# A change to a kernel

A Trainium2 kernel in raw Bass. Each change is traced through the code before it is run; then its result is given, and at the end why.

## The inputs

From the reference program:

~~~python
D_MODEL = 1024
BATCH = 1
SEQ = 512
DEPTH = 2
N_MIXERS = 2
SSM_GROUP = 16
SSM_GROUPS = D_MODEL // SSM_GROUP
SSM_STATE = 64
CONV_WIDTH = 3
FFN_HIDDEN = ((8 * D_MODEL + 3 * 256 - 1) // (3 * 256)) * 256
N_SSM_LAYERS = (DEPTH + 1) // 2
N_CONV_LAYERS = DEPTH // 2
RMS_EPS = 1e-6
DT_MIN = 1e-3
DT_MAX = 1e-1
N_ATTN_LAYERS = (DEPTH + 1) // 2
N_HGRN_LAYERS = DEPTH // 2
ATTN_HEAD_DIM = 64
ATTN_HEADS = D_MODEL // ATTN_HEAD_DIM
DILATED_PATTERNS = ((128, 1), (512, 4), (2048, 16))
N_GROUPS = len(DILATED_PATTERNS)
ROPE_THETA = 10000.0
HGRN_EXPAND = 128
HGRN_HEADS = D_MODEL // HGRN_EXPAND
HGRN_DK = HGRN_EXPAND
HGRN_DV = D_MODEL // HGRN_HEADS
HGRN_CHUNK = 64
D_FF = 4 * D_MODEL
LN_EPS = 1e-5
DEEPNORM_ALPHA = (2 * DEPTH) ** 0.25
DEEPNORM_BETA = (8 * DEPTH) ** -0.25
F32 = jnp.float32
_drawn_inputs = setup_inputs
def setup_inputs(seed=0):
    out = dict(first_inputs(seed))
    for name, value in second_inputs(seed + 1).items():
        if name != "x":
            out[name + "_2"] = value
    return out
def setup_inputs(seed=0):
    import zlib
    import numpy as np
    out = dict(_drawn_inputs(seed))
    spreads = {}
    factors = {'norm1_g': 4.498,
     'norm2_g': 6.319,
     'b_ada': 2.91,
     'ssm_a_re': 64.0,
     'ssm_a_im': 47.384,
     'ssm_log_step': 55.64,
     'ssm_b_re': 64.0,
     'ssm_b_im': 64.0,
     'ssm_c_re': 64.0,
     'ssm_c_im': 64.0,
     'final_g': 2.819,
     'hgrn_norm_g_2': 24.077,
     'lb_logits_2': 8.0}
    for name, (base, spread) in spreads.items():
        noise = np.random.default_rng([zlib.crc32(name.encode()), seed]).standard_normal(out[name].shape)
        drawn = base * np.exp(spread * noise) if base else spread * noise
        out[name] = __import__('jax').numpy.asarray(drawn.astype(out[name].dtype))
    for name, factor in factors.items():
        out[name] = (out[name] * factor).astype(out[name].dtype)
    return out
~~~

## The kernel

This version passes the check below. Parts that the changes do not touch are left out, as marked.

~~~python
import itertools
import math
from contextlib import ExitStack
import numpy as np
from concourse import mybir
from concourse.alu_op_type import AluOpType as ALU
F32 = mybir.dt.float32
F32R = mybir.dt.float32r
BF16 = mybir.dt.bfloat16
I32 = mybir.dt.int32
ACT = mybir.ActivationFunctionType
AX = mybir.AxisListType
P = 128
D = 1024
T = 512
KT = D // P
# ... lines 17 to 20 left out
CL = 8
NC_S5 = T // CL
# ... lines 23 to 50 left out
def build(nc, xT, xU, cT, adaw, bada, norms, s5a, s5bc, s5d, wstream, convw, lnp, hgn, lbl,
          rot, masks, hmask, consts, jsel, gsel, out):
    with ExitStack() as ctx:
# ... lines 54 to 56 left out
        def sb(name, shape, dt=F32, c=ctx):
            return c.enter_context(nc.sbuf_tensor(name, shape, dt))
        X = sb("X", [P, KT, T])
        Gh = sb("Gh", [P, KT, T], F32R)
        Gl = sb("Gl", [P, KT, T], F32R)
        raw = sb("raw", [P, 2, HALF])
        cst = sb("cst", [P, 3 * P + 4])
        ident, ones_d, ones_h = cst[:, 0:P], cst[:, P:2 * P], cst[:, 2 * P:3 * P]
        MODS = sb("MODS", [P, 96])
        NRM = sb("NRM", [P, 5, KT])
        AM = sb("AM", [P, 4, KT])
        LNP = sb("LNP", [P, 8, KT])
        CW = sb("CW", [P, 3, KT])
        HG = sb("HG", [P, KT])
        LB = sb("LB", [P, 4, KT])
        S5D = sb("S5D", [P, KT])
        sq = sb("sq", [P, 2, T])
# ... lines 74 to 106 stand in the diff
        Xin = sb("Xin", [P, 2, 4, NC_S5 + 1], c=s5)
        Yi = sb("Yi", [P, 8, 4, 16], c=s5)
        yv = sb("yv", [P, T], c=s5)
        yg = sb("yg", [P, T], c=s5)
        s5.close()
        Hh = sb("Hh", [P, KT, T], F32R)
        Hl = sb("Hl", [P, KT, T], F32R)
# ... lines 114 to 132 left out
        QKT = ([QKb[x // 2][:, x % 2, :] for x in range(6)], [QK[:, x, :] for x in range(6)])
# ... lines 134 to 157 left out
        SS = sb("SS", [P, 7, P], c=hg)
# ... lines 159 to 192 left out
        class Order:
            def __init__(self, eng, s):
                self.eng, self.s, self.n = eng, s, 0
            def step(self, ins):
                ins.then_inc(self.s, 1)
                self.n += 1
            def sync(self):
                self.eng.wait_ge(self.s, self.n)
            def link(self, ins):
                self.step(ins)
                self.sync()
        s5_s = {n: sem("s5_" + n) for n in (
            "fir", "mods", "cact", "ab", "sel", "rn", "ru", "abu", "tab", "e", "f", "tr", "ftc", "kx", "kf", "inc",
            "xin", "inter", "yi", "y", "gh", "gl", "xr", "us", "xu", "u", "bb", "nc", "prm_a", "prm_v")}
# ... lines 207 to 242 left out
        hg_s = {n: sem("hg_" + n) for n in (
# ... lines 244 to 265 left out
            "r0",
            "on",
            "gh",
            "gl")}
# ... lines 270 to 282 stand in the diff
            for a in range(2):
                sp.dma_start(raw[:, a, :], adaw[a]).then_inc(raw_in[a], 16)
            sp.dma_start(XU[:, :, :], xU).then_inc(xu_in, 16)
            for a in range(2, N_ADA_S5):
# ... lines 287 to 327 left out
            sp.dma_start(out, X[:, :, :]).then_inc(out_done, 16)
            sp.wait_ge(out_done, 16)
        @block.tensor
        def _(pe):
            mm = nc.tensor.matmul
            def norm_sums(n, bank, ln):
                pe.wait_ge(nm_sa, 6 * n)
                mm(PS[:, bank, :], ones_d, SQA, start=True, stop=False)
                if ln is not None:
# ... lines 337 to 339 left out
                    mm(PS[:, bank + 1, :], ones_d, X[:, KT - 1, :], start=False, stop=True).then_inc(nm_mean, 1)
                pe.wait_ge(nm_sq, 8 * n + 8)
                mm(PS[:, bank, :], ones_d, sq[:, 1, :], start=False, stop=True).then_inc(nm_mm, 1)
            pe.wait_ge(consts_in, 160)
            for k in range(KT):
                pe.wait_ge(nm_sq, k + 1)
                mm(PS[:, 7, :], ones_d, sq[:, k % 2, :], start=k == 0, stop=k == KT - 1).then_inc(nm_mm, 1)
            pe.wait_ge(s5_s["ab"], 1)
            for g8 in range(8):
                last = mm(PS[:, 1, 16 * g8:16 * g8 + 16], GS[:, g8, :], AB_f[:, :, :].rearrange("p a t -> p (a t)"), start=True, stop=True)
            last.then_inc(s5_s["sel"], 1)
            pe.wait_ge(s5_s["rn"], 1)
            rr = Rn[0:1, :].rearrange("p (c j) -> p j c", j=CL)
            for j in range(CL):
# ... lines 354 to 383 stand in the diff
                for i in range(4):
                    for c in range(2):
                        for e in range(2):
# ... lines 387 to 399 stand in the diff
                for i in range(4):
# ... lines 401 to 418 stand in the diff
                    for e in range(2):
                        r = slice(64 * e, 64 * e + 64)
                        last = mm(yp[r, :, j], Yi[r, j, :, :].rearrange("p g h -> p (g h)"), ident[r, 64 * e:64 * e + 64],
                                  start=False, stop=j == CL - 1, skip_group_check=True)
# ... lines 423 to 454 left out
            def after_hidden(first):
                return lambda k: pe.wait_ge(hid_l, first + k + 1)
            def swiglu(p0, n, name):
                h0 = HID[name]
                p, done = p0, 0
                for ci, tiles in enumerate(DFF_CHUNKS0):
                    for j in range(tiles // 2):
                        first = ci == 0 and j == 0
# ... lines 463 to 471 left out
            def sq_relu(p0, n, name, ln):
                h0 = HID[name]
                for ci in range(4):
                    for j in range(4):
                        p = p0 + 4 * ci + j
                        first = ci == 0 and j == 0
                        if j < 2:
                            product(p, j % 2, KT, 4, Hh, Hl, by_k=first, ready=after_norm(n) if first else None, lead=6)
                        elif j == 3 and ci == 3:
                            last_product(p, n + 1, KT, ln)
                        else:
                            product(p, j % 2, KT, 4, Gh, Gl, by_k=j == 2, ready=after_hidden(h0 + 8 * ci) if j == 2 else None)
            def last_product(p, n, kt, ln=None):
                product(p, p % 2, kt, 4, Gh, Gl)
# ... lines 486 to 492 stand in the diff
            last_product(P_SSM + 3, 1, KT)
            swiglu(P_FFN_A, 1, "A")
            for j in range(8):
                product(P_CONV + j, (P_CONV + j) % 2, KT, 3, Hh, Hl, by_k=j == 0, ready=after_norm(2) if j == 0 else None)
            product(P_CONVO, P_CONVO % 2, KT, 4, Gh, Gl, by_k=True, ready=after_hidden(HID["CV"]))
# ... lines 498 to 653 left out
            for un in range(4):
# ... lines 655 to 687 left out
                for h in range(2):
# ... lines 689 to 700 left out
                    if h == 0:
                        pe.wait_ge(hg_s["sq"], g + 1)
                        mm(PS[:, 1, :], ones_h, sq[:, 0, :], start=True, stop=True).then_inc(hg_s["ms"], 1)
                pe.wait_ge(hg_s["sq"], 2 * un + 2)
                mm(PS[:, 5, :], ones_h, sq[:, 1, :], start=True, stop=True).then_inc(hg_s["ms"], 1)
            product(P_HGRNO, P_HGRNO % 2, KT, 4, Gh, Gl, by_k=True, ready=lambda k: pe.wait_ge(hg_s["gl"], k + 1))
# ... lines 707 to 709 left out
        def _(act):
            o = Order(act, a_ord)
            A = nc.scalar.activation
            def squares(n, ks=range(KT)):
                for k in ks:
# ... lines 715 to 722 left out
                    A(SQA if n and k == 0 else sq[:, k % 2, :], X[:, k, :], ACT.Square).then_inc(nm_sq, 1)
            def rsqrt_estimate(n):
                act.wait_ge(nm_v, n + 1)
                o.link(A(nv[:, 1, :], nv[:, 2, :], ACT.Ln))
                A(Rn[:, :], nv[:, 1, :], ACT.Exp, scale=-0.5).then_inc(nm_r0, 1)
            def split(p, widths):
                s = p % 2
                for h in range(2):
# ... lines 731 to 733 left out
                    nc.scalar.copy(w_high(p, h, widths[h]), raw[:, h, 0:widths[h]]).then_inc(split_h, 1)
# ... lines 735 to 737 left out
            def norm(n, shift=None):
# ... lines 739 to 743 left out
                for k in range(KT):
                    act.wait_ge(nm_t, 8 * (n - 1) + k + 1)
                    if shift is None:
                        nc.scalar.copy(by_class(Hh[:, k, :]), X[:, k, :].rearrange("p (n r) -> p n r", r=4)).then_inc(nm_h, 1)
                    else:
                        A(Hh[:, k, :], tmp[:, k % 4, :], ACT.Identity, bias=shift(k)).then_inc(nm_h, 1)
            act.wait_ge(consts_in, 160)
            A(c_act[:, :], c_act[:, :], ACT.Silu).then_inc(s5_s["cact"], 1)
            nc.scalar.mul(nC[:, :, :, :], BC[:, 2:4, :, :], -1.0).then_inc(s5_s["nc"], 1)
            act.wait_ge(s5_s["prm_v"], 1)
            A(prm[:, 10, :], prm[:, 9, :], ACT.Sin).then_inc(s5_s["prm_a"], 1)
            A(prm[:, 11, :], prm[:, 9, :], ACT.Sin, scale=0.5).then_inc(s5_s["prm_a"], 1)
            act.wait_ge(x_in, 16)
            squares(0)
            act.wait_ge(nm_v, 1)
# ... lines 759 to 768 stand in the diff
            def s5_u(t):
                act.wait_ge(s5_s["xr"], t + 1)
                A(u_s[:, t % 2, :], u_s[:, t % 2, :], ACT.Identity, bias=AB_f[:, 1, t:t + 1]).then_inc(s5_s["us"], 1)
            def s5_uu(t):
                act.wait_ge(s5_s["xu"], t + 1)
                for g in range(8):
                    last = A(U_s[:, t % 2, g, :], U_s[:, t % 2, g, :], ACT.Identity, scale=AB_U[:, g, t:t + 1], bias=AB_U[:, g, 8 + t:9 + t])
# ... lines 776 to 780 left out
            for t in range(KT):
# ... lines 782 to 786 left out
                nc.scalar.copy(Yi[:, :, :, :].rearrange("p j g h -> p g j h"),
                               PS[:, 5, :].rearrange("p (g j h) -> p g j h", g=4, j=8)).then_inc(s5_s["yi"], 1)
                if t + 1 < KT:
                    s5_u(t + 1)
# ... lines 791 to 800 stand in the diff
            act.wait_ge(s5_s["mods"], 1)
            for j in range(4):
                p = P_SSM + j
                ahead(p)
                if j == 0:
                    act.wait_ge(c2_in, 32)
                    A(c_act2[:, :], c_act2[:, :], ACT.Silu).then_inc(c2_act, 1)
                if j:
                    squares(1, range(2 * j - 2, 2 * j))
                for m in range(2):
# ... lines 811 to 813 left out
                    A(tmp[:, m, :], PS[:, 4 * (p % 2) + 2 + m, :], ACT.Sigmoid).then_inc(hid_t, 1)
# ... lines 815 to 821 left out
            def up_pair(p, func, g0, nt):
                ahead(p)
                for m in range(nt):
# ... lines 825 to 828 left out
                    A(tmp[:, t % 4, :], PS[:, 4 * (p % 2) + m, :], func).then_inc(hid_t, 1)
                hc[0] += nt
                act_free(hc[0])
                for m in range(nt):
                    t = hc[1] + m
                    act.wait_ge(hid_f, 8 + t + 1)
                    nc.scalar.copy(Gh[:, g0 + m, :], tmp[:, t % 4, :]).then_inc(hid_h, 1)
# ... lines 836 to 852 left out
            A(LB[:, 2, :], LB[:, 2, :], ACT.Sigmoid).then_inc(lb_done, 1)
            for j in range(8):
# ... lines 855 to 859 left out
                A(tmp[:, 2, :], PS[:, 4 * (p % 2) + 1, :], ACT.Identity).then_inc(hid_t, 1)
# ... lines 861 to 863 left out
                nc.scalar.copy(Gh[:, j, :], tmp[:, 3, :]).then_inc(hid_h, 1)
# ... lines 865 to 870 left out
            def attn_swap(un, i):
# ... lines 872 to 875 left out
                for a in range(4):
                    ins = nc.scalar.copy(swp[i % 2][32 * a:32 * a + 32, :], PS[32 * (a ^ 1):32 * (a ^ 1) + 32, attn_bank(un, i), :])
                ins.then_inc(at_s["swap"], 1)
            def attn_exp(un, r):
                for h in range(2):
                    act.wait_ge(at_s["max"], 8 * un + 2 * r + h + 1)
                    j = 2 * (r % 2) + h
                    A(Pr[h][:, :], Pr[h][:, :], ACT.Exp, bias=sm[:, 0, j:j + 1], scale=-1.0, accum_out=sm[:, 1, j:j + 1]).then_inc(at_s["p"], 1)
            def attn_pt(un, r):
                for h in range(2):
# ... lines 886 to 888 left out
                    nc.scalar.copy(PT[h][:, :], PS[:, 4 + h, :]).then_inc(at_s["ptc"], 1)
            def attn_v0t(un):
# ... lines 891 to 893 left out
                for f in range(2):
                    nc.scalar.copy(by_block(V0T, f), by_class2(PS[:, attn_bank(un, 6), :], f)).then_inc(at_s["v0t"], 1)
            def attn_v12(un, i):
# ... lines 897 to 899 left out
                nc.scalar.copy(V12[:, 2 * i - 14:2 * i - 12, :].rearrange("p r e -> p (r e)"), PS[:, attn_bank(un, i), :]).then_inc(at_s["v"], 1)
            def attn_v0(un):
                for i, lo, hi in ((9, 0, 4), (10, 4, 6)):
                    act.wait_ge(at_s["v0x"], 2 * un + i - 8)
                    nc.scalar.copy(V0[:, lo:hi, :].rearrange("p j e -> p (j e)"), PS[:, attn_bank(un, i), 0:(hi - lo) * P]).then_inc(at_s["v0"], 1)
            def split_half(p, h):
# ... lines 906 to 911 left out
                nc.scalar.copy(w_high(p, h, w), raw[:, h, 0:w]).then_inc(split_h, 1)
# ... lines 913 to 957 left out
            for un in range(4):
                p = P_HGRN + 2 * un
                ahead(p)
                if un:
                    act.wait_ge(hg_s["gl"], 2 * un)
                for h in range(2):
                    act.wait_ge(acc_ready, 4 * p + 1 + h)
                    A(Hf[h][:, :], PS[:, h, :], ACT.Sigmoid).then_inc(hg_s["sf"], 1)
                    A(Hemb[h][:, :], PS[:, h, :], ACT.Sigmoid, scale=-1.0).then_inc(hg_s["sf"], 1)
                for h in range(2):
                    act.wait_ge(hg_s["f"], 2 * un + h + 1)
                    A(Hf[h][:, :], Hf[h][:, :], ACT.Ln).then_inc(hg_s["ln"], 1)
                for h in range(2):
                    g = 2 * un + h
                    act.wait_ge(hg_s["b"], g + 1)
                    A(Heb[h][:, :], Hb[h][:, :], ACT.Exp).then_inc(hg_s["ex"], 1)
                    act.wait_ge(hg_s["k1"], g + 1)
                    A(Hemb[h][:, :], Hb[h][:, :], ACT.Exp, scale=-1.0).then_inc(hg_s["ex"], 1)
                    act.wait_ge(hg_s["bd"], g + 1)
                    A(Hf[h][:, :], Hf[h][:, :], ACT.Exp).then_inc(hg_s["ex"], 1)
                act.wait_ge(hg_s["ex"], 6 * un + 6)
                for h in range(2):
                    act.wait_ge(acc_ready, 4 * p + 3 + h)
                    A(Hb[h][:, :], PS[:, 2 + h, :], ACT.Sigmoid).then_inc(hg_s["sg"], 1)
                ahead(p + 1)
                act.wait_ge(acc_ready, 4 * (p + 2))
                nc.scalar.copy(HV[:, :, :], PS[:, 4:8, 0:256]).then_inc(hg_s["v"], 1)
                for h in range(2):
# ... lines 986 to 988 left out
                    nc.scalar.copy(HkT[h][:, :], PS[:, 4 * h + 1, :]).then_inc(hg_s["ktc"], 1)
                for h in range(2):
                    g = 2 * un + h
                    act.wait_ge(hg_s["o"], g + 1)
                    A(sq[:, h, :], PS[:, 4 * h, :], ACT.Square).then_inc(hg_s["sq"], 1)
                    nc.scalar.copy(Hkd[h][:, :], PS[:, 4 * h, :]).then_inc(hg_s["oc"], 1)
# ... lines 995 to 1000 left out
                for h in range(2):
                    A(Hr[h][:, :], Hln[h][:, :], ACT.Exp, scale=-0.5).then_inc(hg_s["r0"], 1)
                for h in range(2):
                    g = 2 * un + h
                    act.wait_ge(hg_s["on"], g + 1)
                    nc.scalar.copy(Gh[:, g, :], Hon[:, :]).then_inc(hg_s["gh"], 1)
# ... lines 1007 to 1014 left out
        def _(dve):
            o = Order(dve, v_ord)
            V_ = nc.vector
            TT, TS, STT = V_.tensor_tensor, V_.tensor_scalar, V_.scalar_tensor_tensor
            link, step, sync = o.link, o.step, o.sync
            def low(p, widths):
                s = p % 2
                for h in range(2):
                    dve.wait_ge(split_h, 2 * p + h + 1)
                    w = w_high(p, h, widths[h]).bitcast(F32)
                    TT(w_low(p, h, widths[h]), raw[:, h, 0:widths[h]], w, ALU.subtract).then_inc(split_l, 1)
# ... lines 1026 to 1034 left out
            def ada(a):
                dve.wait_ge(raw_in[a % 2], 16 * (a // 2 + 1))
                for m in range(2):
                    w = raw[:, a % 2, m * D:(m + 1) * D]
                    ins = STT(w, w, 1.0, c_act[:, :], ALU.mult, ALU.mult, accum_out=MODS[:, 2 * a + m:2 * a + m + 1])
                    if m:
                        ins.then_inc(ada_used, 1)
# ... lines 1042 to 1118 left out
            for i in range(9):
# ... lines 1120 to 1124 left out
                step(TT(pr[13], src[1], src[1], ALU.mult))
                link(TT(pr[14], src[0], src[1], ALU.mult))
                step(TT(dst[0], pr[12], pr[13], ALU.subtract))
# ... lines 1128 to 1131 left out
            link(V_.tensor_copy(RHO[:, :, :], pr[12].rearrange("p (i o) -> p i o", o=1).broadcast_to([P, 32, NC_S5])))
            step(V_.memset(RHO[:, :, 0:1], 0.0))
            step(V_.memset(CS[:, 0, :, 0:1], 1.0))
            step(V_.memset(Xin[:, :, :, 0:1], 0.0))
            link(V_.memset(CS[:, 1, :, 0:1], 0.0))
            for k in range(6):
# ... lines 1138 to 1150 stand in the diff
            link(TT(yv[:, :], u_s[:, 0, :], u_s[:, 0, :], ALU.mult))
            link(STT(yv[:, :], yv[:, :], -0.5, yg[:, :], ALU.mult, ALU.mult))
            STT(Rn[:, :], yv[:, :], 1.5, u_s[:, 0, :], ALU.add, ALU.mult).then_inc(s5_s["rn"], 1)
            ada(6)
            ada(7)
            dve.wait_ge(ada_used, 8)
            link(TT(MODS[:, 0:16], MODS[:, 0:16], bada_s[:, 0:16], ALU.add))
            step(V_.tensor_copy(AB_f[:, 1, :], MODS[:, 0:8]))
            link(STT(AB_f[:, 0, :], MODS[:, 8:16], 1.0, NRM[:, 0, :], ALU.add, ALU.mult))
            dve.sem_inc(s5_s["ab"], 1)
            dve.wait_ge(s5_s["sel"], 1)
# ... lines 1162 to 1190 stand in the diff
                    return a.rearrange("p (o n) -> p o n", o=1).broadcast_to([P, 2, 4 * NC_S5])
                co, si = (twice(CS[:, x, 4 * t:4 * t + 4, :].rearrange(fl)) for x in range(2))
                rho = RHO[:, 4 * t:4 * t + 4, :].rearrange(fl)
                S, Q = (PS[:, bank, :].rearrange("p (x n) -> p x n", x=2) for bank in (4, 6))
                dve.wait_ge(s5_s["inc"], t + 1)
                step(TT(Q, S, co, ALU.mult))
                step(TT(rt[:, :, :], S, si, ALU.mult))
                sync()
                step(TT(Q[:, 0], Q[:, 0], rt[:, 1], ALU.add))
                step(TT(Q[:, 1], Q[:, 1], rt[:, 0], ALU.subtract))
                sync()
                for c in range(2):
                    step(V_.tensor_tensor_scan(S[:, c], rho, Q[:, c], 0.0, ALU.mult, ALU.add))
                sync()
                step(TT(Q, S, co, ALU.mult))
                step(TT(rt[:, :, :], S, si, ALU.mult))
                sync()
                if t:
                    dve.wait_ge(s5_s["inter"], t)
                q, r2 = ([a[:, x].rearrange("p (i c) -> p i c", i=4) for x in range(2)] for a in (Q, rt))
                step(TT(Xin[:, 0, :, 1:], q[0], r2[1], ALU.subtract))
                step(TT(Xin[:, 1, :, 1:], q[1], r2[0], ALU.add))
                sync()
# ... lines 1214 to 1232 stand in the diff
                    dve.wait_ge(ada_used, N_ADA_S5)
                    link(TT(MODS[:, 16:24], MODS[:, 16:24], bada_s[:, 16:24], ALU.add))
                    dve.sem_inc(s5_s["mods"], 1)
                if t + 1 < KT:
# ... lines 1237 to 1239 left out
            s5_low(KT - 1)
            def ada2(a):
                dve.wait_ge(ada2_in[a % 2], 16 * (a // 2 + 1))
                for m in range(2):
                    w = adab[:, a % 2, m * D:(m + 1) * D]
                    ins = STT(w, w, 1.0, c_act2[:, :], ALU.mult, ALU.mult, accum_out=MODS[:, 24 + 2 * a + m:25 + 2 * a + m])
                    if m:
                        ins.then_inc(ada2_used, 1)
# ... lines 1248 to 1255 left out
            for j in range(4):
# ... lines 1257 to 1271 left out
                for m in range(2):
# ... lines 1273 to 1275 left out
                    STT(tmp[:, 2 + m, :], v, MODS[:, 16 + t:17 + t], tmp[:, m, :], ALU.mult, ALU.mult).then_inc(hid_f, 1)
                    dve.wait_ge(hid_f, t + 1)
                    TT(X[:, t, :], X[:, t, :], tmp[:, 2 + m, :], ALU.add).then_inc(nm_x, 1)
                dve.sem_inc(free_dve, 1)
            add_square(1, 6)
            def norm(n, gain, bias, eps, ln=None, last=False):
                AHEAD = 3
                bank = 4 * ((LAST[n] + 1) % 2)
                if ln is not None:
# ... lines 1285 to 1288 left out
                    STT(nv[:, 2, :], PS[:, bank, :], eps, nv[:, 0, :], ALU.add, ALU.add).then_inc(nm_v, 1)
# ... lines 1290 to 1297 left out
                def scaled(k):
                    if ln is not None:
                        if k >= AHEAD:
                            link(TT(tmp[:, k % 4, :], X[:, k, :], mu[:, :], ALU.subtract))
                        STT(tmp[:, k % 4, :], tmp[:, k % 4, :], gain(k), Rn[:, :], ALU.mult, ALU.mult).then_inc(nm_t, 1)
                    elif bias is None:
                        STT(X[:, k, :], X[:, k, :], gain(k), Rn[:, :], ALU.mult, ALU.mult).then_inc(nm_t, 1)
                    else:
                        STT(tmp[:, k % 4, :], X[:, k, :], gain(k), Rn[:, :], ALU.mult, ALU.mult).then_inc(nm_t, 1)
                def lowp(k):
                    hh = Hh[:, k, :].bitcast(F32)
                    if ln is not None:
                        dve.wait_ge(nm_t, 8 * (n - 1) + k + 1)
                        if last:
                            TS(X[:, k, :], tmp[:, k % 4, :], bias(k), None, ALU.add).then_inc(nm_l, 1)
# ... lines 1313 to 1315 left out
                        TT(Hl[:, k, :], X[:, k, :], hh, ALU.subtract).then_inc(nm_l, 1)
                    elif bias is None:
                        dve.wait_ge(nm_h, 8 * (n - 1) + k + 1)
                        TT(by_class(Hl[:, k, :]), X[:, k, :].rearrange("p (n r) -> p n r", r=4), by_class(hh), ALU.subtract).then_inc(nm_l, 1)
                    else:
                        dve.wait_ge(nm_h, 8 * (n - 1) + k + 1)
                        STT(Hl[:, k, :], tmp[:, k % 4, :], bias(k), hh, ALU.add, ALU.subtract).then_inc(nm_l, 1)
# ... lines 1323 to 1328 left out
            def hidden_out(t, g):
                dve.wait_ge(hid_h, t + 1)
                TT(Gl[:, g, :], tmp[:, t % 4, :], Gh[:, g, :].bitcast(F32), ALU.subtract).then_inc(hid_l, 1)
# ... lines 1332 to 1344 left out
            def down(p, m0, add, final=None, ln=False, fetch=True):
                if fetch:
                    ahead(p)
                for m in range(4):
# ... lines 1349 to 1352 left out
                    ins = add(m0 + m, PS[:, 4 * (p % 2) + m, :])
# ... lines 1354 to 1356 left out
                    ins.then_inc(nm_x, 1)
                    k = m0 + m
                    if ln and 1 <= k < KT - 1:
                        dve.wait_ge(nm_x, 8 * (final - 1) + k + 1)
                        sync()
                        ins = TT(nv[:, 0, :], X[:, 0, :] if k == 1 else nv[:, 0, :], X[:, k, :], ALU.add)
                        if k < KT - 2:
                            step(ins)
                        else:
                            ins.then_inc(nm_xs, 1)
# ... lines 1367 to 1420 left out
            TT(LB[:, 2, :], LB[:, 1, :], LB[:, 0, :], ALU.subtract).then_inc(lb_diff, 1)
            link(V_.memset(CVb[:, 0:2], 0.0))
            for j in range(8):
# ... lines 1424 to 1437 left out
                TT(Gl[:, j, :], tmp[:, 3, :], Gh[:, j, :].bitcast(F32), ALU.subtract).then_inc(hid_l, 1)
# ... lines 1439 to 1446 left out
            def attn_rot(un, i):
# ... lines 1448 to 1455 left out
                if i == 1:
                    for f in range(2):
                        ins = TT(by_block(QKT[un % 2][1], f), by_class2(tmp[:, 0, :], f), by_class2(tmp[:, 1, :], f), ALU.add)
                        if f == 0:
                            step(ins)
                    ins.then_inc(at_s["qk"], 1)
# ... lines 1462 to 1465 left out
            def attn_max(un, r):
                dve.wait_ge(at_s["s"], 4 * un + r + 1)
                for h in range(2):
                    j = 2 * (r % 2) + h
                    V_.tensor_tensor_reduce(Pr[h][:, :], PS[:, 4 + h, :], MK[:, r, :], -0.125, 3.0e38, ALU.add, ALU.min, sm[:, 0, j:j + 1]).then_inc(at_s["max"], 1)
# ... lines 1471 to 1476 left out
            def attn_out(un):
# ... lines 1478 to 1481 left out
                TT(Gl[:, un, :].rearrange("p (n r) -> p r n", r=4), src, hi.bitcast(F32), ALU.subtract).then_inc(at_s["otl"], 1)
            def low_half(p, h):
                dve.wait_ge(split_h, 2 * p + h + 1)
                w = half_width(p)[h]
                TT(w_low(p, h, w), raw[:, h, 0:w], w_high(p, h, w).bitcast(F32), ALU.subtract).then_inc(split_l, 1)
# ... lines 1487 to 1515 left out
            for un in range(4):
# ... lines 1517 to 1525 left out
                for h in range(2):
                    g = 2 * un + h
                    dve.wait_ge(hg_s["ln"], g + 1)
                    V_.tensor_tensor_scan(Hb[h][:, :], RST[:, :], Hf[h][:, :], 0.0, ALU.mult, ALU.add).then_inc(hg_s["b"], 1)
                    dve.wait_ge(hg_s["b"], g + 1)
                    bb = Hb[h][:, :].rearrange("p (c i) -> p c i", i=64)
                    TT(Hf[h][:, :].rearrange("p (c i) -> p c i", i=64), bb[:, :, 63:64].broadcast_to([P, 8, 64]), bb, ALU.subtract).then_inc(hg_s["bd"], 1)
# ... lines 1533 to 1550 left out
                for h in range(2):
# ... lines 1552 to 1556 left out
                    for c in range(1, 7):
                        ins = STT(SS[:, c, :], SS[:, c - 1, :], Heb[h][:, 64 * c + 63:64 * c + 64], PS[:, 4 * h + 2 + c % 2, (c // 2) * P:(c // 2) * P + P],
# ... lines 1559 to 1561 left out
                        else:
                            ins.then_inc(hg_s["st"], 1)
# ... lines 1564 to 1570 left out
                for h in range(2):
# ... lines 1572 to 1575 left out
                    STT(Hon[:, :], Hkd[h][:, :], HG[:, g:g + 1], Hr[h][:, :], ALU.mult, ALU.mult).then_inc(hg_s["on"], 1)
                    dve.wait_ge(hg_s["gh"], g + 1)
                    TT(Gl[:, g, :], Hon[:, :], Gh[:, g, :].bitcast(F32), ALU.subtract).then_inc(hg_s["gl"], 1)
# ... lines 1579 to 1584 left out
        def _(pool):
            g_ = nc.gpsimd
            n = [0]
            def link(ins):
                ins.then_inc(pord, 1)
                n[0] += 1
                pool.wait_ge(pord, n[0])
            pord = sem("pool_ord")
            TTg = g_.tensor_tensor
            def s5_f(t):
                b, i0 = t % 2, 4 * t
                def qcoef(c):
                    return QP[:, c, :, i0:i0 + 4].rearrange("p j (i o) -> p i j o", o=1).broadcast_to([P, 4, 8, 16])
                def bmat(c):
                    return BC[:, c, i0:i0 + 4, :].rearrange("p i (o h) -> p i o h", o=1).broadcast_to([P, 4, 8, 16])
                if t:
                    pool.wait_ge(s5_s["f"], t)
# ... lines 1602 to 1608 stand in the diff
                link(TTg(ftmp[:, 1], qcoef(1), bmat(0), ALU.mult))
                TTg(Ft[:, b, 1], ftmp[:, 0], ftmp[:, 1], ALU.add).then_inc(s5_s["f"], 1)
# ... lines 1611 to 1619 stand in the diff
                link(TTg(etmp[:, 0], coef(0), mat(cr), ALU.mult))
                link(TTg(etmp[:, 1], coef(1), mat(ci), ALU.mult))
                if t >= 2:
                    pool.wait_ge(s5_s["kx"], t - 1)
                    pool.wait_ge(s5_s["inter"], t - 1)
                link(TTg(Et[:, b, 0], etmp[:, 0], etmp[:, 1], ALU.subtract))
                link(TTg(etmp[:, 0], coef(0), mat(nC[:, 1]), ALU.mult))
                link(TTg(etmp[:, 1], coef(1), mat(nC[:, 0]), ALU.mult))
                TTg(Et[:, b, 1], etmp[:, 0], etmp[:, 1], ALU.add).then_inc(s5_s["e"], 1)
# ... lines 1629 to 1635 left out
            pool.wait_ge(s5_s["gl"], KT)
# ... lines 1637 to 1644 left out
def layout(x, c, norm1_g, norm2_g, w_ada, b_ada, ssm_a_re, ssm_a_im, ssm_log_step, ssm_b_re, ssm_b_im, ssm_c_re, ssm_c_im,
# ... lines 1646 to 1728 left out
    ang = (np.arange(T, dtype=f)[:, None] * inv.astype(f)[None, :]).astype(f)
    cosr, sinr = np.cos(ang).astype(f).T, np.sin(ang).astype(f).T
    cm = np.arange(T).reshape(P, 4).T.reshape(T)
    cosr, sinr = cosr[:, cm], sinr[:, cm]
    a["rot"] = np.ascontiguousarray(np.stack([np.tile(cosr, (4, 1)), np.concatenate([-sinr, sinr, -sinr, sinr])], 1))
    m = np.zeros((P, 4, 512), f)
    n0 = np.array(KEY0)[i // 32]
    c = np.arange(256)
    key = 4 * (n0[:, None] + (c // 64 % 2 * 32 + c % 32)[None, :]) + (c // P * 2 + c // 32 % 2)[None, :]
    d1 = i[:, None] - i[None, :]
    for r in range(4):
        dist = (4 * i + r)[:, None] - key
        m[:, r, 0:256] = np.where((dist >= 0) & (dist <= P), 0.0, NEG)
# ... lines 1742 to 1752 stand in the diff
    gs = np.zeros((P, 8, P), f)
    for j in range(8):
        js[0, j, 16 * (7 - j):16 * (7 - j) + 16] = 1
        for hh in range(16):
# ... lines 1757 to 1759 left out
NAMES = ["xT", "xU", "cT", "adaw", "bada", "norms", "s5a", "s5bc", "s5d", "wstream", "convw", "lnp", "hgn", "lbl",
         "rot", "masks", "hmask", "consts", "jsel", "gsel"]
# ... lines 1762 to 1776 left out
~~~

## The check

Each version is built for the chip and then run in the instruction-level simulator with its race detector on. The run must end, and the outputs must be finite and agree with the reference within bounds. A version can fail by a data race, a semaphore race, a deadlock, NaN or inf, wrong values, a read of memory that it has not written, or a refusal by the build. The simulator fills memory that was never written with NaN and refuses most reads of bytes that still belong to an earlier tile.

## Change 1, to the kernel above

~~~diff
--- before.py
+++ after.py
@@ -74,33 +74,34 @@
         Rn = sb("Rn", [P, T])
         PS = ctx.enter_context(nc.psum_tensor("PS", [P, 8, 512], F32))
         s5 = ExitStack()
-        Et = sb("Et", [P, 2, 2, 9, 4, 16], c=s5)
+        Et = sb("Et", [P, 2, 2, 8, 4, 16], c=s5)
         Ft = sb("Ft", [P, 2, 2, 4, 8, 16], c=s5)
-        etmp = sb("etmp", [P, 2, 9, 4, 16], c=s5)
+        etmp = sb("etmp", [P, 2, 8, 4, 16], c=s5)
         ftmp = sb("ftmp", [P, 2, 4, 8, 16], c=s5)
         nC = sb("nC", [P, 2, 32, 16], c=s5)
         Bb = sb("Bb", [P, 2, 2, 64], c=s5)
         tw = sb("tw", [P, 2, 32], c=s5)
         AB_U = sb("AB_U", [P, 8, 16], c=s5)
-        S5A = sb("S5A", [P, 3, 32], c=s5)
-        BM = sb("BM", [P, 64], c=s5)
+        PW = sb("PW", [P, 2, 6, 32], c=s5)
+        pad = sb("pad", [P, 32], c=s5)
+        BM = sb("BM", [P, 2, 64], c=s5)
         prmi = sb("prmi", [P, 32], I32, c=s5)
         XU = sb("XU", [P, 64, NC_S5], c=s5)
         BC = sb("BC", [P, 4, 32, 16], c=s5)
         RHO = sb("RHO", [P, 32, NC_S5], c=s5)
         CS = sb("CS", [P, 2, 32, NC_S5], c=s5)
         bada_s = sb("bada_s", [P, 48], c=s5)
+        S5A = sb("S5A", [P, 3, 32], c=s5)
         c_act = sb("c_act", [P, D], c=s5)
         GS = sb("GS", [P, 8, P], c=s5)
         JS = sb("JS", [1, 8, P], c=s5)
         prm = sb("prm", [P, 24, 32], c=s5)
         AP_ = sb("AP_", [P, 2, 9, 32], c=s5)
         QP = sb("QP", [P, 2, 8, 32], c=s5)
-        PW = sb("PW", [P, 2, 6, 32], c=s5)
         AB_f = sb("AB_f", [P, 2, KT], c=s5)
         RU = sb("RU", [P, NC_S5], c=s5)
         FT = sb("FT", [P, 2, 4, P], c=s5)
-        Kf = sb("Kf", [P, 8, P], c=s5)
+        Kf = sb("Kf", [P, 8, 64], c=s5)
         u_s = sb("u_s", [P, 2, T], c=s5)
         U_s = sb("U_s", [P, 2, 8, NC_S5], c=s5)
         rt = sb("rt", [P, 2, 4 * NC_S5], c=s5)
@@ -270,13 +271,11 @@
         block = ctx.enter_context(nc.Block())
         def by_class(a):
             return a.rearrange("p (r n) -> p n r", r=4)
-        def y_bank(t):
-            return 7 * (t % 2)
         HID = {"A": 0, "CV": 22, "B": 30, "C": 52, "D": 84}
         @block.sync
         def _(sp):
             for dst, src in ((cst[:, 0:3 * P], consts[:, :]), (c_act[:, :], cT), (S5A[:, :, :], s5a), (BC[:, :, :, :], s5bc),
-                             (BM[:, :], hmask[:, 4 * P + T:4 * P + T + 64]), (NRM[:, :, :], norms),
+                             (BM[:, :, :], hmask[:, 4 * P + T:].rearrange("p (x n) -> p x n", x=2)), (NRM[:, :, :], norms),
                              (bada_s[:, :], bada[:, 0:48]), (S5D[:, :], s5d), (GS[:, :, :], gsel), (JS[:, :, :], jsel)):
                 sp.dma_start(dst, src).then_inc(consts_in, 16)
             sp.dma_start(X[:, :, :], xT).then_inc(x_in, 16)
@@ -354,30 +353,34 @@
                 last = mm(PS[:, 2, 0:NC_S5], JS[:, j, :], rr[:, j, :], start=j == 0, stop=j == CL - 1)
             last.then_inc(s5_s["ru"], 1)
             pe.wait_ge(s5_s["abu"], 1)
-            def s5_transposes(t):
-                b = t % 2
+            def s5_transposes(t, c):
                 pe.wait_ge(s5_s["f"], t + 1)
-                if t:
-                    pe.wait_ge(s5_s["ftc"], t)
-                for c in range(2):
-                    for i in range(4):
-                        last = nc.tensor.transpose(PS[:, 1 + c, i * P:(i + 1) * P], Ft[:, b, c, i, :, :].rearrange("p j h -> p (j h)"), ident)
+                if t or c:
+                    pe.wait_ge(s5_s["ftc"], 2 * t + c)
+                for i in range(4):
+                    last = nc.tensor.transpose(PS[:, 1, i * P:(i + 1) * P], Ft[:, t % 2, c, i, :, :].rearrange("p j h -> p (j h)"), ident)
                 last.then_inc(s5_s["tr"], 1)
             def s5_lags(t):
                 b = t % 2
                 pe.wait_ge(s5_s["bb"], t + 1)
-                pe.wait_ge(s5_s["e"], t + 1)
                 if t:
                     pe.wait_ge(s5_s["kf"], t)
+                first = (BC[:, 2], nC[:, 1])
                 for c in range(2):
                     for e in range(2):
                         r = slice(64 * e, 64 * e + 64)
-                        last = mm(PS[r, 3, :], Bb[r, b, c, :], Et[r, b, c, 0:8, :, :].rearrange("p l i h -> p (l i h)"),
-                                  start=c == 0, stop=c == 1)
+                        mm(PS[r, 3, 0:64], Bb[r, b, c, :], first[c][r, 4 * t:4 * t + 4, :].rearrange("p i h -> p (i h)"),
+                           start=c == 0, stop=c == 1, skip_group_check=True)
+                pe.wait_ge(s5_s["e"], t + 1)
+                for c in range(2):
+                    for e in range(2):
+                        r = slice(64 * e, 64 * e + 64)
+                        last = mm(PS[r, 3, 64:], Bb[r, b, c, :], Et[r, b, c, 0:7, :, :].rearrange("p l i h -> p (l i h)"),
+                                  start=c == 0, stop=c == 1, skip_group_check=True)
                 last.then_inc(s5_s["kx"], 1)
             def s5_increments(t):
                 b = t % 2
-                pe.wait_ge(s5_s["ftc"], t + 1)
+                pe.wait_ge(s5_s["ftc"], 2 * t + 2)
                 pe.wait_ge(s5_s["u"], t + 1)
                 if t:
                     pe.wait_ge(s5_s["xin"], t)
@@ -387,13 +390,16 @@
                             last = mm(PS[64 * e:64 * e + 64, 4, c * 256 + i * 64:c * 256 + i * 64 + 64],
                                       FT[:, c, i, 64 * e:64 * e + 64], U_s[:, b, 4 * e + i, :], start=True, stop=True)
                 last.then_inc(s5_s["inc"], 1)
-            s5_transposes(0)
+            s5_transposes(0, 0)
+            s5_transposes(0, 1)
             s5_increments(0)
             for t in range(KT):
                 b = t % 2
                 if t + 1 < KT:
-                    s5_transposes(t + 1)
+                    s5_transposes(t + 1, 0)
                 s5_lags(t)
+                if t + 1 < KT:
+                    s5_transposes(t + 1, 1)
                 pe.wait_ge(s5_s["xin"], t + 1)
                 if t:
                     pe.wait_ge(s5_s["yi"], t)
@@ -401,18 +407,20 @@
                     for c in range(2):
                         for e in range(2):
                             r = slice(64 * e, 64 * e + 64)
-                            last = mm(PS[r, 5, i * P:(i + 1) * P], Xin[r, c, i, 0:NC_S5], Et[r, b, c, 1:9, i, :], start=c == 0, stop=c == 1)
+                            last = mm(PS[r, 5, i * P:(i + 1) * P], Xin[r, c, i, 0:NC_S5], Et[r, b, c, :, i, :], start=c == 0, stop=c == 1)
                 last.then_inc(s5_s["inter"], 1)
                 if t + 1 < KT:
                     s5_increments(t + 1)
                 pe.wait_ge(s5_s["kf"], t + 1)
                 pe.wait_ge(s5_s["us"], t + 1)
-                if t >= 2:
-                    pe.wait_ge(s5_s["gh"], t - 1)
-                yp = PS[:, y_bank(t), :].rearrange("p (c j) -> p c j", j=CL)
+                if t:
+                    pe.wait_ge(s5_s["gl"], t)
+                yp = PS[:, 7, :].rearrange("p (c j) -> p c j", j=CL)
                 uv = u_s[:, b, :].rearrange("p (c j) -> p c j", j=CL)
                 for l in range(CL):
-                    last = mm(yp[:, :, l:CL], Kf[:, l, :], uv[:, :, 0:CL - l], start=l == 0, stop=False, skip_group_check=True)
+                    for e in range(2):
+                        r = slice(64 * e, 64 * e + 64)
+                        last = mm(yp[r, :, l:CL], Kf[r, l, :], uv[r, :, 0:CL - l], start=l == 0, stop=False, skip_group_check=True)
                 last.then_inc(s5_s["fir"], 1)
                 pe.wait_ge(s5_s["yi"], t + 1)
                 for j in range(CL):
@@ -486,7 +494,6 @@
                 pe.wait_ge(free_act, p)
                 pe.wait_ge(free_dve, p)
                 norm_sums(n, 4 * ((p + 1) % 2), ln)
-            pe.wait_ge(s5_s["gh"], KT - 1)
             for j in range(3):
                 product(P_SSM + j, j % 2, KT, 4, Gh, Gl, by_k=j == 0,
                         ready=(lambda k: pe.wait_ge(s5_s["gl"], k + 1)) if j == 0 else None)
@@ -759,10 +766,11 @@
             o.link(A(yv[:, :], yg[:, :], ACT.Ln))
             A(u_s[:, 0, :], yv[:, :], ACT.Exp, scale=-0.5).then_inc(nm_r0, 1)
             def s5_ft(t):
-                act.wait_ge(s5_s["tr"], t + 1)
                 if t:
                     act.wait_ge(s5_s["inc"], t)
-                nc.scalar.copy(FT[:, :, :, :].rearrange("p c i s -> p (c i s)"), PS[:, 1:3, :].rearrange("p b n -> p (b n)")).then_inc(s5_s["ftc"], 1)
+                for c in range(2):
+                    act.wait_ge(s5_s["tr"], 2 * t + c + 1)
+                    nc.scalar.copy(FT[:, c, :, :].rearrange("p i s -> p (i s)"), PS[:, 1, :]).then_inc(s5_s["ftc"], 1)
                 if t >= 2:
                     act.wait_ge(s5_s["kx"], t - 1)
                 nc.scalar.copy(Bb[:, t % 2].rearrange("p c (i h) -> p c i h", i=4), Ft[:, t % 2, :, :, 0, :]).then_inc(s5_s["bb"], 1)
@@ -791,10 +799,8 @@
                 if t + 2 < KT:
                     s5_uu(t + 2)
                 act.wait_ge(s5_s["y"], t + 1)
-                if t:
-                    act.wait_ge(s5_s["gl"], t)
-                o.link(A(yg[:, :], PS[:, y_bank(t), :], ACT.Gelu_apprx_tanh))
-                nc.scalar.copy(Gh[:, t, :], yg[:, :]).then_inc(s5_s["gh"], 1)
+                o.link(A(PS[:, 7, :], PS[:, 7, :], ACT.Gelu_apprx_tanh))
+                nc.scalar.copy(Gh[:, t, :], PS[:, 7, :]).then_inc(s5_s["gh"], 1)
                 if t == KT - 2:
                     split(0, half_width(0))
             act.wait_ge(s5_s["gl"], KT)
@@ -1138,13 +1144,12 @@
                 n = 1 << k
                 def bc(x):
                     return x.rearrange("p (i o) -> p i o", o=1).broadcast_to([P, 32, n])
-                t0 = Kf[:, :, :].rearrange("p a b -> p (a b)")[:, 0:32 * n].rearrange("p (i c) -> p i c", i=32)
+                t0 = FT[:, :, :, :].rearrange("p a b c -> p (a b c)")[:, 0:32 * n].rearrange("p (i c) -> p i c", i=32)
                 t1 = U_s[:, :, :, :].rearrange("p a b c -> p (a b c)")[:, 0:32 * n].rearrange("p (i c) -> p i c", i=32)
                 cmul(CS[:, 0, :, n:2 * n], CS[:, 1, :, n:2 * n], CS[:, 0, :, 0:n], CS[:, 1, :, 0:n],
                      bc(PW[:, 0, k, :]), bc(PW[:, 1, k, :]), t0, t1)
                 if k in (1, 3):
                     ada(4 + k // 2)
-            step(V_.memset(Kf[:, :, :], 0.0))
             dve.wait_ge(nm_mm, 8)
             TS(yg[:, :], PS[:, 7, :], RMS_EPS, None, ALU.add).then_inc(nm_v, 1)
             dve.wait_ge(nm_r0, 1)
@@ -1162,29 +1167,26 @@
             step(V_.tensor_copy(AB_U[:, :, :].rearrange("p g a -> p (g a)"), PS[:, 1, 0:P]))
             dve.wait_ge(s5_s["ru"], 1)
             link(V_.tensor_copy(RU[:, :], PS[:, 2, 0:NC_S5]))
+            step(V_.tensor_copy(PS[:, 0, 0:NC_S5], RU[:, :]))
+            link(V_.tensor_copy(PS[:, 2, :], Rn[:, :]))
             dve.sem_inc(s5_s["abu"], 1)
             dve.wait_ge(x_in, 16)
             dve.wait_ge(xu_in, 16)
             def s5_u(t):
                 if t >= 2:
                     dve.wait_ge(s5_s["fir"], t - 1)
-                STT(u_s[:, t % 2, :], X[:, t, :], AB_f[:, 0, t:t + 1], Rn[:, :], ALU.mult, ALU.mult).then_inc(s5_s["xr"], 1)
+                STT(u_s[:, t % 2, :], X[:, t, :], AB_f[:, 0, t:t + 1], PS[:, 2, :], ALU.mult, ALU.mult).then_inc(s5_s["xr"], 1)
             def s5_uu(t):
                 if t >= 2:
                     dve.wait_ge(s5_s["inc"], t - 1)
-                TT(U_s[:, t % 2], XU[:, 8 * t:8 * t + 8, :], RU[:, :].rearrange("p (o c) -> p o c", o=1).broadcast_to([P, 8, NC_S5]),
+                TT(U_s[:, t % 2], XU[:, 8 * t:8 * t + 8, :], PS[:, 0, 0:NC_S5].rearrange("p (o c) -> p o c", o=1).broadcast_to([P, 8, NC_S5]),
                    ALU.mult).then_inc(s5_s["xu"], 1)
             def s5_kf(t):
                 dve.wait_ge(s5_s["kx"], t + 1)
                 if t:
                     dve.wait_ge(s5_s["fir"], t)
-                for e in range(2):
-                    r = slice(64 * e, 64 * e + 64)
-                    ins = TT(Kf[r, :, 64 * e:64 * e + 64], PS[r, 3, :].rearrange("p (l n) -> p l n", l=8),
-                             BM[r, :].rearrange("p (o n) -> p o n", o=1).broadcast_to([64, 8, 64]), ALU.mult)
-                    step(ins)
-                sync()
-                STT(Kf[:, 0, :], ident, S5D[:, t:t + 1], Kf[:, 0, :], ALU.mult, ALU.add).then_inc(s5_s["kf"], 1)
+                link(TT(Kf[:, :, :], PS[:, 3, :].rearrange("p (l n) -> p l n", l=8), BM[:, 0:1, :].broadcast_to([P, 8, 64]), ALU.mult))
+                STT(Kf[:, 0, :], BM[:, 1, :], S5D[:, t:t + 1], Kf[:, 0, :], ALU.mult, ALU.add).then_inc(s5_s["kf"], 1)
             fl = "p i c -> p (i c)"
             def s5_states(t):
                 def twice(a):
@@ -1214,19 +1216,19 @@
                 dve.sem_inc(s5_s["xin"], 1)
             def s5_low(t):
                 dve.wait_ge(s5_s["gh"], t + 1)
-                TT(Gl[:, t, :], yg[:, :], Gh[:, t, :].bitcast(F32), ALU.subtract).then_inc(s5_s["gl"], 1)
+                TT(Gl[:, t, :], PS[:, 7, :], Gh[:, t, :].bitcast(F32), ALU.subtract).then_inc(s5_s["gl"], 1)
             s5_uu(0)
             s5_u(0)
             s5_uu(1)
             s5_states(0)
             for t in range(KT):
                 s5_kf(t)
+                if t:
+                    s5_low(t - 1)
                 if t + 1 < KT:
                     s5_u(t + 1)
                 if t + 2 < KT:
                     s5_uu(t + 2)
-                if t:
-                    s5_low(t - 1)
                 if t < 4:
                     ada(8 + t)
                 elif t == 4:
@@ -1602,7 +1604,7 @@
                 link(TTg(ftmp[:, 0], qcoef(0), bmat(0), ALU.mult))
                 link(TTg(ftmp[:, 1], qcoef(1), bmat(1), ALU.mult))
                 if t >= 2:
-                    pool.wait_ge(s5_s["tr"], t - 1)
+                    pool.wait_ge(s5_s["tr"], 2 * t - 2)
                     pool.wait_ge(s5_s["bb"], t - 1)
                 link(TTg(Ft[:, b, 0], ftmp[:, 0], ftmp[:, 1], ALU.subtract))
                 link(TTg(ftmp[:, 0], qcoef(0), bmat(1), ALU.mult))
@@ -1611,9 +1613,9 @@
             def s5_e(t):
                 b, i0 = t % 2, 4 * t
                 def coef(c):
-                    return AP_[:, c, :, i0:i0 + 4].rearrange("p j (i o) -> p j i o", o=1).broadcast_to([P, 9, 4, 16])
+                    return AP_[:, c, 1:, i0:i0 + 4].rearrange("p j (i o) -> p j i o", o=1).broadcast_to([P, 8, 4, 16])
                 def mat(m):
-                    return m[:, i0:i0 + 4, :].rearrange("p (o i) h -> p o i h", o=1).broadcast_to([P, 9, 4, 16])
+                    return m[:, i0:i0 + 4, :].rearrange("p (o i) h -> p o i h", o=1).broadcast_to([P, 8, 4, 16])
                 cr, ci = BC[:, 2], BC[:, 3]
                 if t:
                     pool.wait_ge(s5_s["e"], t)
@@ -1742,11 +1744,12 @@
         m[:, r, 256:384] = np.where(d1 >= 0, 0.0, NEG)
         m[:, r, 384:512] = np.where((d1 >= 0) & (d1 % 4 == 0), 0.0, NEG)
     a["masks"] = (m.view(np.uint32) >> 16).astype(np.uint16)
-    h = np.zeros((P, 4 * P + T + 64), f)
+    h = np.zeros((P, 4 * P + T + 2 * 64), f)
     hm = ((i[:, None] <= i[None, :]) & (i[:, None] // 64 == i[None, :] // 64)).astype(f)
     h[:, 0:4 * P] = np.tile(hm, (1, 4))
     h[:, 4 * P:4 * P + T] = (np.arange(T) % 64 != 0).astype(f)[None]
-    h[:, 4 * P + T:] = (((i % 64) // 16)[:, None] == (np.arange(64) // 16)[None, :]).astype(f)
+    h[:, 4 * P + T + 64:] = (i[:, None] % 64 == np.arange(64)[None, :]).astype(f)
+    h[:, 4 * P + T:4 * P + T + 64] = (((i % 64) // 16)[:, None] == (np.arange(64) // 16)[None, :]).astype(f)
     a["hmask"] = h
     a["consts"] = np.concatenate([np.eye(P, dtype=f), np.full((P, P), 1.0 / D, f), np.full((P, P), 1.0 / P, f)], 1)
     js = np.zeros((1, 8, P), f)
~~~

### Trace

1. The diff, in order.
   - Allocation: `Et` and `etmp` go from 9 lags to 8, `Kf` from 128 to 64 columns, `BM` becomes `[P,2,64]`, `PW` and `S5A` move, `pad` is new.
   - `y_bank` goes and y stays in bank 7. The `BM` load takes 128 columns of `hmask`.
   - PE: `s5_transposes(t, c)` uses bank 1 only. `s5_lags` takes lag 0 from `BC`/`nC`. The `ftc`/`tr` counts double. FIR runs per 64-partition half. The y wait becomes `gl`, and the final `gh` wait goes.
   - ACT: `s5_ft` makes two copies, and Gelu works in place in bank 7.
   - DVE: scratch `t0` moves from `Kf` to `FT`, the `Kf` memset goes, RU is copied to bank 0 and Rn to bank 2. `s5_kf` is one TT plus an STT, and `s5_low` reads bank 7 and comes earlier.
   - Pool: `tr` wait 2t-2, powers 1 to 8. Host: `h` is 64 columns wider.

2. Do later overlays on the s5 space move? In floats per partition before `XU`, the old sum is 2304+2048+1152+1024+1024+256+64+128+96+64+32 = 8192. The new sum is 2048+2048+1024+1024+1024+256+64+128+384+32+128+32 = 8192. That is exactly `Hh`+`Hl` (4096+4096), so `XU`, `BC`, `RHO`, `CS` and `bada_s` keep their addresses. From `c_act` to `QP` the shift is +96. After `PW` leaves it is -288, and after `Kf` it is -800. The total shrinks, so space closes. Which overlay writes reach the shifted tail early is in left-out lines.

3. Lag 0. Old `Et[0]` was coef0·cr − coef1·ci, and the second part was coef0·nC[1] + coef1·nC[0]. For power 0, taken as 1+0i (the fill of `AP_` is left out), these are `BC[:, 2]` and `nC[:, 1]`, exactly `first`. Lags 1..7 now sit in `Et[0:7]`, and the inter step wants powers 1..8, which is all of `Et`. `AP_[:, c, 1:]` has 8 entries, matching `[P, 8, 4, 16]`. The sizes agree: 4·16=64 columns and 7·64=448.

4. Does the second `start=True` in bank 3 destroy columns 0:64? The Trainium skill's PSUM page says first_mm clears bits over the bank and written quadrants, not data. The first group (c=0, then c=1) is finished for both halves before the second opens, and nothing adds to columns 0:64 later. The data stays. Within a group, e=0 and e=1 are in different quadrants, so neither clears the other.

5. Who orders PE's new reads of `nC` and `BC`? `BC` arrived by DMA under `consts_in` 160, which PE waits for. `nC` is an ACT write placed before every `bb` increment. PE waits `bb` ≥ t+1, whose producer is a later ACT instruction on a strict FIFO engine. Overwriting `nC` means writing `Hh`/`Hl`, which belongs to norm 1, long after. `BC` might be overlaid by weight buffers. `split(0, ...)` runs on ACT at t=6 after `y` ≥ 7, while PE's `lags(7)` may still be reading `BC`. Where `w_high` and `w_low` lie is left out, as is the call of `low(0)`. A write there after `s5_kf(7)` would be ordered by `kx` ≥ 8, but the printed lines do not settle this.

6. Transpose counts. PE (0,0): no `ftc` wait, tr=1. ACT copies, ftc=1. PE (0,1) waits ftc 1, tr=2, and ACT makes ftc=2. `increments(0)` waits 2. At t=0, (1,0) waits ftc 2 and gives tr=3, lags(0) runs, and (1,1) waits ftc 3. ACT's `s5_ft(1)` waits inc 1, already given, then tr 3. The last is (7,1), waiting ftc 15, and `increments(7)` waits 16. Bank 1 is never shared at one moment. Pool at t=2 waits tr 2, which is both halves of t=0; at t=7 it waits 12, both halves of t=5. Correct.

7. Could (t+1,1), now in front of inter(t), deadlock with ACT? It needs ACT's `s5_ft(t+1)` to run before ACT waits for inter(t). That call is in left-out lines 782 to 786, ahead of the Yi copy. Its own waits are inc t+1, tr 2t+3, tr 2t+4 and kx t, all given by PE work preceding inter(t). A call put after an `inter` wait would hang, but the natural place is in front of it. The printed part holds no cycle.

8. DVE order. In trip t `s5_low(t-1)` waits gh t, which ACT gives in its trip t-1 after y(t-1). That y needs kf t, us t and gl t-1: kf and gl from DVE trip t-1 or earlier, us from ACT behind an `xr` that DVE gave earlier still. PE y(t) waits gl t, from `s5_low(t-1)` in trip t, and `states(t+1)` needs inc t+2, issued before y(t). No cycle.

9. Bank 7. PE y(t) writes after gl t. ACT waits y t+1 and does Gelu in place with `o.link`, then copies to `Gh` and gives gh. DVE reads after gh t+1, giving gl t+1. One engine at a time. For t=0 the earlier user is the norm sum, read by TS before `rn` and `abu`, which PE waits for. The removed `gh` KT-1 wait: product 0 waits gl up to 8 through `k`, so product 1 finds banks 4 to 7 free.

10. Banks 0 and 2. `RU` is read out of bank 2 with a link before `Rn` is written over it. `abu` follows another link. No printed PE instruction writes either bank until the SSM product, after us 8 and inc 8, and those cover `s5_u(7)` and `s5_uu(7)`. The STT and TT there have one PSUM tensor input each, the form the PSUM page permits. `s5_low` and `s5_kf` likewise have one. The writes are fp32.

11. `Kf` with 64 columns. The old matrix was block diagonal with zero cross blocks, so per-half matmuls with `Kf[r, l, :]` give the same product. `BM[:, 1]` is i%64==n, from `h[:, 4P+T+64:]`, the diagonal for both halves. The mask is in the first 64 columns. l=0 writes all of yp for each half with start, so later accumulations find their bits set. All of `Kf` is written by the TT, so the memset is not missed.

12. Scratch `FT`: 2·4·128=1024 = 32·32 at k=5. The next foreign writer is ACT after tr 1, behind `abu`. `FT` is fully rewritten before `increments(0)`.

13. The counts, banks, shapes and values shown are consistent. What remains are the unseen overlay writes near `BC` and the place of `s5_ft`. The riskiest new access is PE's read of `BC`/`nC` in `s5_lags`; for `nC` it is closed by `pe.wait_ge(s5_s["bb"], t + 1)`. The forecast is a pass, with a data race next.

Verdict before the run: it passes the check (chance of passing: 71 in 100).

### Result

The version passed the check. It also gave the right result on a Trainium2 chip.

## Why change 1 passed

A near version read memory that it had not written, or went out of bounds:

~~~text
RuntimeError: Attempt to read data for sbuf tensor BM (id: 31) accessed memory that's potentially conflicting with
  - Wh (line 58, 
~~~

From that version to this one:

~~~diff
--- before.py
+++ after.py
@@ -84,5 +84,5 @@
         AB_U = sb("AB_U", [P, 8, 16], c=s5)
         PW = sb("PW", [P, 2, 6, 32], c=s5)
-        S5A = sb("S5A", [P, 3, 32], c=s5)
+        pad = sb("pad", [P, 32], c=s5)
         BM = sb("BM", [P, 2, 64], c=s5)
         prmi = sb("prmi", [P, 32], I32, c=s5)
@@ -92,4 +92,5 @@
         CS = sb("CS", [P, 2, 32, NC_S5], c=s5)
         bada_s = sb("bada_s", [P, 48], c=s5)
+        S5A = sb("S5A", [P, 3, 32], c=s5)
         c_act = sb("c_act", [P, D], c=s5)
         GS = sb("GS", [P, 8, P], c=s5)
~~~

The easiest break was the address map. `Hh` and `Hl` (4096 floats each per partition) reuse the s5 space, and `Wh` evidently follows them. In the near version the buffers before `BM` add up to 2048+2048+1024+1024+1024+256+64+128+384+96 = 8096. `BM`, now 128 floats, then covers 8096 to 8224 and crosses the 8192 boundary by 32 floats. The message names exactly that pair, `BM` read against `Wh`.

Likely the read is the late `s5_kf` use of `BM` against weights split early by `split(0, half_width(0))`. The printed message does not show the instructions.

Here `pad = sb("pad", [P, 32], c=s5)` takes the place of the 96-float `S5A`. `BM` covers 8032 to 8160 and `prmi` ends at 8192, so both lie under `Hh`/`Hl`, which norm 1 writes only later. `S5A` moves behind `bada_s`, and `XU` through `bada_s` keep their old addresses.

The rule comes from the message and the check: the simulator refuses most reads of bytes that already belong to another tensor. The sizes come from the code.

The trace in hindsight. Step 2 decided it: both sums, 8192 and 8192, recount correctly, and so do the tail shifts +96, -288 and -800. It did not say that `BM`, which `s5_kf` reads up to the last t, ends only 32 floats below the boundary, nor that `Wh` lies past it. Step 13 put the main risk at `BC`/`nC` instead. Steps 5 and 7 rested partly on left-out lines: the place of `w_high`/`w_low` and of the `s5_ft` call. Step 3 took power 0 as 1+0i, also unprinted. The pass settles these for the simulator: no conflict on `BC`, no hang, right values. The chip run also gave the right result.

To carry over. When buffers that a later allocation overlays are resized or reordered, add up the offset of each one against the boundary between the late-written and the early-written overlay, not only the total.
